# A change to a kernel

A Trainium2 kernel in raw Bass. Each change is traced through the code before it is run; then its result is given, and at the end why.

## The inputs

From the reference program:

~~~python
D_MODEL = 1024
BATCH = 1
SEQ = 256
DEPTH = 2
CHUNK = 64
GDN_HEADS = 4
GDN_DK = 128
GDN_DV = 128
CONV_K = 4
GDN_QK = GDN_HEADS * GDN_DK
GDN_V = GDN_HEADS * GDN_DV
CONV_CH = 2 * GDN_QK + GDN_V
SWA_Q_HEADS = 8
SWA_KV_HEADS = 2
SWA_HEAD_DIM = 64
SWA_Q = SWA_Q_HEADS * SWA_HEAD_DIM
SWA_KV = SWA_KV_HEADS * SWA_HEAD_DIM
WINDOW = 128
WINDOW_CHUNKS = WINDOW // CHUNK
ROT_DIM = SWA_HEAD_DIM // 4
ROPE_THETA = 500000.0
D_FF = 3584
N_EXPERTS = 8
TOP_K = 2
EPS = 1e-6
IN_SPLITS = (GDN_QK, GDN_QK, GDN_V, GDN_V, GDN_HEADS, GDN_HEADS,
             SWA_Q, SWA_KV, SWA_KV, D_MODEL, D_MODEL)
IN_WIDTH = sum(IN_SPLITS)
kernel_name = "hybrid_gdn_swa_moe_block"
~~~

The reference program's inputs, by name, type and shape:

~~~text
x: float32 [1, 256, 1024]
c: float32 [1, 1024]
positions: int32 [1, 256]
ada_w: float32 [2, 1024, 6144]
ada_b: float32 [2, 6144]
norm_mix_w: float32 [2, 1024]
norm_ffn_w: float32 [2, 1024]
w_in: float32 [2, 1024, 4872]
conv_w: float32 [2, 4, 1536]
a_log: float32 [2, 4]
dt_bias: float32 [2, 4]
gdn_norm_w: float32 [2, 128]
sinks: float32 [2, 8]
w_a_out: float32 [2, 512, 1024]
w_b_out: float32 [2, 512, 1024]
w_mix_out: float32 [2, 1024, 1024]
ffn_w_gate: float32 [1, 1024, 3584]
ffn_w_up: float32 [1, 1024, 3584]
ffn_w_down: float32 [1, 3584, 1024]
router_w: float32 [1, 1024, 8]
router_b: float32 [1, 8]
moe_w_gate: float32 [1, 8, 1024, 3584]
moe_w_up: float32 [1, 8, 1024, 3584]
moe_w_down: float32 [1, 8, 3584, 1024]
final_norm_w: float32 [1024]
~~~

## The kernel

This version passes the check below. Parts that the changes do not touch are left out, as marked.

~~~python
import math
from contextlib import ExitStack
import numpy as np
import concourse.bass as bass
from concourse import mybir
F32 = mybir.dt.float32
F32R = mybir.dt.float32r
BF16 = mybir.dt.bfloat16
I32 = mybir.dt.int32
ALU = mybir.AluOpType
ACT = mybir.ActivationFunctionType
AX = mybir.AxisListType
P = 128
# ... lines 14 to 17 left out
def build_program(nc, x, c, positions, ada_w, ada_b, norm_mix_w, norm_ffn_w, w_in, conv_w, a_log,
                  dt_bias, gdn_norm_w, sinks, w_a_out, w_b_out, w_mix_out, ffn_w_gate, ffn_w_up,
                  ffn_w_down, router_w, router_b, moe_w_gate, moe_w_up, moe_w_down, final_norm_w, out):
    D = x.shape[2]
    T = x.shape[1]
    L = ada_w.shape[0]
    KO = D // P
    TB = T // P
# ... lines 26 to 33 left out
    E = moe_w_gate.shape[1]
    FC = F // 512
    ROT = DH // 4
    HALF = ROT // 2
# ... lines 38 to 89 left out
    u_of = {k: n for n, (k, _) in enumerate(units)}
    split_keys = [k for k, pe_ in units if pe_]
    s_of = {k: n for n, k in enumerate(split_keys)}
# ... lines 93 to 96 left out
    for s, k in enumerate(split_keys):
# ... lines 98 to 113 left out
    mp = {k: n for n, k in enumerate(moe_units)}
    assert len(moe_units) == MU
    turned_after = {(mp[("d", f - 1, 0)] if f else mp[("g", 1, 0)]): f for f in range(FC)}
    def k_rows(ap):
        return ap.rearrange("(k p) n -> p k n", p=P)
    def unit_dram(key):
        kind, l = key[0], key[1]
        if kind == "ada":
            q, kh = key[2:]
            return k_rows(ada_w[l, kh * 512:(kh + 1) * 512, q * 512:(q + 1) * 512]), 4
        if kind == "qkvz":
            return k_rows(w_in[l, :, key[2] * 256:(key[2] + 1) * 256]), 8
        if kind == "swq":
            return k_rows(w_in[l, key[2] * 512:(key[2] + 1) * 512, C_SWA:C_SWA + 512]), 4
        if kind == "swkv":
            return k_rows(w_in[l, :, C_SWA + 512:C_SWA + 768]), 8
        if kind == "gate":
            return k_rows(w_in[l, :, C_GATE + key[2] * 256:C_GATE + (key[2] + 1) * 256]), 8
        if kind == "wa":
            return k_rows(w_a_out[l, :, key[2] * 512:(key[2] + 1) * 512]), 4
        if kind == "mix":
            cc, kh = key[2:]
            return k_rows(w_mix_out[l, kh * 512:(kh + 1) * 512, cc * 512:(cc + 1) * 512]), 4
        if kind in ("fg", "fu"):
            w = ffn_w_gate if kind == "fg" else ffn_w_up
            return k_rows(w[0, :, l * 256:(l + 1) * 256]), 8
        assert kind == "fd"
        return k_rows(ffn_w_down[0, l * 256:(l + 1) * 256, :]), 2
    ctx = ExitStack()
    with ctx:
        def sb(name, shape, dt=F32, where=ctx):
            return where.enter_context(nc.sbuf_tensor(name, shape, dt))
# ... lines 146 to 151 stand in the diff
        xs = sb("xs", [P, TB, D])
        hT_hi = sb("hT_hi", [P, KO, T], F32R)
        hT_lo = sb("hT_lo", [P, KO, T], F32R)
        ident = sb("ident", [P, P])
        ones = sb("ones", [P, P])
        incl_blk = sb("incl_blk", [P, P])
# ... lines 158 to 169 left out
        eps_c = sb("eps_c", [P, 1])
        one_c = sb("one_c", [P, 1])
        w_ba = sb("w_ba", [P, L, KO, 2 * H])
        w_router = sb("w_router", [P, KO, E])
        head_rows = sb("head_rows", [P, 3 * L * H])
        sink_rows = sb("sink_rows", [P, L, NQH])
        rb_row = sb("rb_row", [P, E])
# ... lines 177 to 183 left out
        meta = sb("meta", [P, 4], I32)
# ... lines 185 to 191 left out
        def wk(at, *shape):
            n = int(np.prod(shape))
            v = work[:, at:at + n]
# ... lines 195 to 199 left out
        m_xn = wk(0, TB, D)
# ... lines 201 to 204 left out
        pos_i = wk(14848, 2 * TB)[:, 0:TB].bitcast(I32)
# ... lines 206 to 228 left out
        X = wk(8192, TB * H, P)
# ... lines 230 to 240 left out
        m_gt = wk(12032, D)
# ... lines 242 to 246 left out
        f_xn = sb("f_xn", [P, TB, D], F32, gf)
# ... lines 248 to 252 left out
        f_gt = sb("f_gt", [P, D], F32, gf)
        f_dg = sb("f_dg", [P, KO, P], F32, gf)
        gf.close()
        ge = ExitStack()
        e_xn = sb("e_xn", [P, TB, D], F32, ge)
        e_tmp = sb("e_tmp", [P, KO, T], F32, ge)
        e_acc = sb("e_acc", [P, TB, D], F32, ge)
        e_xf = sb("e_xf", [P, KO, P], F32, ge)
        xg_hi = sb("xg_hi", [P, KO, P], F32R, ge)
        xg_lo = sb("xg_lo", [P, KO, P], F32R, ge)
        e_g = [sb(f"e_g{i}", [P, 512], F32, ge) for i in range(2)]
        e_h = [sb(f"e_h{i}", [P, 512], F32, ge) for i in range(2)]
        h_hi = [sb(f"h_hi{i}", [P, 4, P], F32R, ge) for i in range(2)]
# ... lines 266 to 271 stand in the diff
        fw_row = sb("fw_row", [P, D], F32, ge)
        upper = sb("upper", [P, P], F32, ge)
        slots = sb("slots", [P, P], F32, ge)
        lg = sb("lg", [P, 12, TB, E], F32, ge)
        rsm = sb("rsm", [P, 24, E], F32, ge)
        slot_of = sb("slot_of", [P, TB, E + 4], F32, ge)
        wt_of = sb("wt_of", [P, TB, E + 4], F32, ge)
        cur = sb("cur", [P, 4, TB], F32, ge)
        metaf = sb("metaf", [P, 4], F32, ge)
        ge.close()
# ... lines 282 to 291 left out
        dve_c = sem("dve_chain")
# ... lines 293 to 305 left out
        xn_s = sem("xn_ready")
# ... lines 307 to 382 left out
        logit_ps = sem("logits_in_psum")
# ... lines 384 to 387 left out
        route_s = sem("routing_ready")
        p_s = sem("perm_ready")
        ga_ps = sem("gather_in_psum")
        ga_s = sem("gather_read")
        xgh_s = sem("xg_hi_ready")
        xg_s = sem("xg_ready")
        pw_s = sem("weighted_perm_ready")
        pwt_ps = sem("weighted_perm_turned")
        pwt_s = sem("weighted_perm_T_ready")
        ms_s = sem("expert_silu")
        mh_s = sem("expert_hidden")
        mt_ps = sem("expert_hidden_turned")
        mhh_s = sem("expert_hidden_hi")
# ... lines 401 to 407 stand in the diff
        SETUP_B = 16 * (7 + TB)
        landed_at, level = [], [0] * RING
        for u, (key, _) in enumerate(units):
            level[u % RING] += 16 * (G if key[0] == "wb" else 1)
            landed_at.append(level[u % RING])
# ... lines 413 to 425 left out
        def _(sp):
# ... lines 427 to 455 left out
            for u in range(RING):
                load(u)
                if u == 2:
                    sp.dma_start(xs[:], x[0].rearrange("(b p) d -> p b d", p=P)).then_inc(x_in, 16)
# ... lines 460 to 477 left out
            def expert_loads(item, e):
                for n, (kind, fc, half) in enumerate(moe_units):
                    sp.wait_ge(taken, U0 + n - RING + 1 + item * MU)
                    slot = n % RING
                    if kind == "d":
                        src = moe_w_down[0, e, fc * 512 + half * 256:fc * 512 + (half + 1) * 256, :]
                        k = 2
                    else:
                        w = moe_w_gate if kind == "g" else moe_w_up
# ... lines 487 to 490 left out
            with sp.Fori(0, E) as e:
                expert_loads(e, e)
            sp.wait_ge(route_s, 1)
            n_items = sp.value_load(meta[0:1, 0:1], min_val=E, max_val=E + 3)
            with sp.If(n_items > E):
                with sp.Fori(E, n_items) as item:
                    e = sp.value_load(meta[0:1, bass.ds(item - (E - 1), 1)], min_val=0, max_val=E - 1)
                    expert_loads(item, e)
            sp.dma_start(fw_row[:], final_norm_w.partition_broadcast(P)).then_inc(fin_s, 16)
            for tb in range(TB):
                sp.wait_ge(out_s, tb + 1)
                sp.dma_start(out[0, tb * P:(tb + 1) * P, :], e_acc[:, tb, :]).then_inc(stored, 16)
            sp.wait_ge(stored, 16 * TB)
        @block.gpsimd
        def _(pool):
            n_chain = [0]
            def link(ins):
                n_chain[0] += 1
                ins.then_inc(pool_c, 1)
                pool.wait_ge(pool_c, n_chain[0])
# ... lines 511 to 514 left out
            pool.memset(eps_c[:], EPS)
            pool.memset(one_c[:], 1.0)
            link(pool.memset(pick[:], 0.0))
            pool.memset(pick[:, NQ - 1:NQ], 1.0)
            link(pool.memset(ones[:], 1.0))
            link(pool.memset(ident[:], 0.0))
            pool.affine_select(out=ident[:], in_=ident[:], compare_op=ALU.not_equal, fill=1.0, base=0,
                               pattern=[[-1, P]], channel_multiplier=1).then_inc(consts, 1)
            for k in range(2):
                for i in range(HALF):
                    ins = pool.memset(invf[:, k * HALF + i:k * HALF + i + 1],
                                      float(np.float32(ROPE_THETA) ** np.float32(-2.0 * i / ROT)))
# ... lines 527 to 554 left out
            for l in range(L):
                pool.wait_ge(sw_s, 6 * (l + 1))
                cs = [rope[:, :, i, :].unsqueeze(2).to_broadcast([P, TB, 10, HALF]) for i in range(2)]
                x1, x2 = a_qk[:, :, :, 0:HALF], a_qk[:, :, :, HALF:ROT]
                pr = [a_rt[:, i, :].rearrange("p (t h e) -> p t h e", t=TB, h=10) for i in range(4)]
                pool.tensor_tensor(pr[0], x1, cs[1], ALU.mult)
                pool.tensor_tensor(pr[1], x2, cs[0], ALU.mult)
                pool.tensor_tensor(pr[2], x2, cs[1], ALU.mult)
                link(pool.tensor_tensor(pr[3], x1, cs[0], ALU.mult))
# ... lines 564 to 575 stand in the diff
            def link(ins):
                n_chain[0] += 1
                ins.then_inc(act_c, 1)
                act.wait_ge(act_c, n_chain[0])
            done = [0]
            def hi(u_wait, ring_slot, buf, free):
# ... lines 582 to 595 left out
            def ada_copy(n, bank):
                act.wait_ge(ada_sum, n)
                act.copy(ada_rows[0:NQ, :], ps[bank][0:NQ, :]).then_inc(ada_row, 1)
            def norm(m, tmp, ready):
                act.activation(stat[:, 15:16], one_c[:], ACT.Sqrt)
                for tb in range(TB):
                    act.wait_ge(*ready[tb])
                    act.activation(tmp[:, tb * 4:(tb + 1) * 4, :].rearrange("p a b -> p (a b)"), xs[:, tb, :],
                                   ACT.Square, accum_out=stat[:, tb:tb + 1]).then_inc(ssq, 1)
                act.wait_ge(ssq, 2 * m + 2)
                act.activation(stat[:, 2:4], stat[:, 0:2], ACT.Sqrt, bias=eps_c[:, 0:1],
                               scale=1.0 / D).then_inc(rstd_s, 1)
# ... lines 608 to 613 left out
            for l in range(L):
# ... lines 615 to 650 left out
                for j in range(4):
                    act.wait_ge(l2_ps, 4 * l + j + 1)
                    act.activation(rinv[:, 2 * j:2 * j + 2, :].rearrange("p a b -> p (a b)"), ps[4 + j][:],
                                   ACT.Ln, bias=eps_c[:, 0:1]).then_inc(ln_s, 1)
# ... lines 655 to 661 left out
                act.activation(gb[:, 4], gb[:, 4], ACT.Ln, bias=one_c[:, 0:1]).then_inc(beta_e, 1)
# ... lines 663 to 705 left out
                exp_map(4, [X[:, tb * H:(tb + 1) * H, :] for tb in range(TB)], 6)
# ... lines 707 to 717 left out
                for n in range(NCH):
                    rows = slice((n % 2) * CHUNK, (n % 2 + 1) * CHUNK)
# ... lines 720 to 735 left out
                for n in range(2):
                    act.activation(o_r[:, 2 * n:2 * n + 2, :].rearrange("p a b -> p (a b)"), ps[4 + n][:],
                                   ACT.Ln, bias=eps_c[:, 0:1], scale=1.0 / DK).then_inc(ln2_s, 1)
# ... lines 739 to 772 left out
            act.activation(lg[:, 8, :, 0:1], lg[:, 8, :, 0:1], ACT.Exp).then_inc(lge_s, 1)
            act.wait_ge(gt_ps, 4)
            act.copy(e_gt[:, 0:512], ps[0][:])
            act.copy(e_gt[:, 512:1024], ps[1][:]).then_inc(gt_s, 1)
            act.wait_ge(ga_s, 2)
            act.copy(xg_hi[:], e_xf[:]).then_inc(xgh_s, 1)
            act.copy(stat[:, 9:10], one_c[:]).then_inc(ms_s, 1)
# ... lines 780 to 786 stand in the diff
            with act.Fori(0, n_items) as i:
                def split(p):
                    act.wait_ge(landed[p % RING],
                                16 * (MU // RING) * i + (level[p % RING] + 16 * (p // RING + 1)))
                    act.wait_ge(split_used, MU * i + (S0 + p - NS_MOE + 1))
# ... lines 792 to 795 left out
                for p, (kind, fc, half) in enumerate(moe_units):
                    if p + 2 < MU:
                        split(p + 2)
                    if kind == "g" and half == 1:
                        act.wait_ge(split_used, MU * i + (S0 + p + 1))
                        act.wait_ge(mh_s, FC * i + max(fc, 1))
                        act.activation(e_g[fc % 2][:], ps[2 * (fc % 2)][:], ACT.Silu).then_inc(ms_s, 1)
                    f = turned_after.get(p)
                    if f is not None:
                        act.wait_ge(mt_ps, FC * i + (f + 2))
                        act.wait_ge(split_used, MU * i + (S0 + (mp[("d", f - 2, 1)] + 1 if f >= 2 else 0)))
                        act.copy(h_hi[f % 2][:].rearrange("p a b -> p (a b)"), ps[4][:]).then_inc(mhh_s, 1)
                    if (kind, fc, half) == ("d", FC - 2, 1):
                        act.wait_ge(ga_s, 2 * i + 4)
                        act.wait_ge(split_used, MU * i + (S0 + mp[("u", FC - 1, 1)] + 1))
                        act.copy(xg_hi[:], e_xf[:]).then_inc(xgh_s, 1)
            copy_y(n_items)
            norm(4, e_tmp, [(xf_s, TB + tb + 1) for tb in range(TB)])
        @block.tensor
        def _(pe):
# ... lines 816 to 828 left out
            def ada_piece(l, q, bank, first, last):
                pe.wait_ge(taken, u_of[("ada", l, q, 1)] + 1)
                pe.matmul(ps[bank][0:NQ, :], pick[:, NQ - 1 - q:2 * NQ - 1 - q], ada_acc[:, (NQ * l + q) % 2, :],
                          start=first, stop=last).then_inc(ada_sum if last else ada_used, 1)
            def ada_turn(n, bank):
                pe.wait_ge(ada_row, n)
                for t in range(4):
                    ins = pe.transpose(ps[bank][:, NQ * t:NQ * (t + 1)], ada_rows[0:NQ, t * P:(t + 1) * P],
                                       ident[0:NQ, 0:NQ])
                ins.then_inc(ada_ps, 1)
            def tokens(tb):
                return slice(tb * P, (tb + 1) * P)
            def turn_x(m, xn):
                pe.wait_ge(xn_s, 2 * m + 2)
                for kp in range(4):
                    for k in range(2):
                        for tb in range(TB):
                            ins = pe.transpose(ps[4 + kp][:, k * T + tb * P:k * T + (tb + 1) * P],
                                               xn[:, tb, (2 * kp + k) * P:(2 * kp + k + 1) * P], ident[:])
                    ins.then_inc(xnT, 1)
            def one_block(key, bank, t, m=None):
                wh, wl = parts(key, KO)
                for ko in range(KO):
                    if m is not None and t == 0 and ko % 2 == 0:
                        pe.wait_ge(h_s, 4 * m + ko // 2 + 1)
                    ins = by_channel(ps[bank][:, t * T:(t + 1) * T], wh[:, ko, t * P:(t + 1) * P],
                                     wl[:, ko, t * P:(t + 1) * P], hT_hi[:, ko, :], hT_lo[:, ko, :],
                                     ko == 0, ko == KO - 1)
                if t == 1:
                    ins.then_inc(split_used, 1)
            def two_blocks(key, bank, m=None):
                for t in range(2):
                    one_block(key, bank, t, m)
            def gate_row(n, dg, banks):
                pe.wait_ge(gtd_s, n)
                for k in range(2):
                    ins = pe.matmul(ps[banks[k]][:], ones[:],
# ... lines 866 to 869 left out
            pe.transpose(ps[0][:, 0:P], prm_a, ident[:])
            pe.transpose(ps[0][:, P:2 * P], prm_b, ident[:]).then_inc(prm_t, 1)
            for l in range(L):
# ... lines 873 to 883 left out
                def l2(j):
                    pe.wait_ge(sq_s, 4 * l + j + 1)
                    pe.matmul(ps[4 + j][:], ones[:], sq[j % 2], start=True, stop=True).then_inc(l2_ps, 1)
# ... lines 887 to 903 left out
                for kh in range(2):
                    wh, wl = parts(("swq", l, kh), 4)
                    for tb in range(TB):
                        for kk in range(4):
                            ko = 4 * kh + kk
# ... lines 909 to 1110 left out
                for n in range(2):
                    ins = pe.matmul(ps[4 + n][:], ones[:], o_sq[:, 2 * n:2 * n + 2, :].rearrange("p a b -> p (a b)"),
# ... lines 1113 to 1125 left out
                for kh in range(2):
                    pe.wait_ge(y_s, 2 * l + kh + 1)
                    for cc in range(2):
                        wh, wl = parts(("mix", l, cc, kh), 4)
                        for tb in range(TB):
                            for kk in range(4):
                                ko = 4 * kh + kk
                                ins = by_token(ps[2 * cc + tb][:], hT_hi[:, ko, tokens(tb)], hT_lo[:, ko, tokens(tb)],
                                               wh[:, kk, :], wl[:, kk, :], ko == 0, ko == KO - 1)
# ... lines 1135 to 1137 left out
                if l == 0:
                    turn_x(1, f_xn)
                    def f_down(i):
                        wh, wl = parts(("fd", i), 2)
                        pe.wait_ge(fhl_s, i + 1)
                        for tb in range(TB):
                            for hf in range(2):
                                for ft in range(2):
                                    cs = slice(hf * 512, (hf + 1) * 512)
                                    ins = by_token(ps[4 + 2 * tb + hf][:], f_hi[i % 2][:, ft, tokens(tb)],
                                                   f_lo[i % 2][:, ft, tokens(tb)], wh[:, ft, cs], wl[:, ft, cs],
# ... lines 1149 to 1165 left out
                    gate_row(2, f_dg, (2, 3))
                    f_down(2 * FC - 1)
            turn_x(3, e_xn)
            for ko in range(KO):
                if ko % 2 == 0:
                    pe.wait_ge(hmod, 4 * 3 + ko // 2 + 1)
# ... lines 1172 to 1178 stand in the diff
            ins.then_inc(logit_ps, 1)
            gate_row(4, e_xf, (0, 1))
# ... lines 1181 to 1187 stand in the diff
            def gather(piece, done, bank=5):
                if done is not None:
                    pe.wait_ge(ga_s, done)
                for k in range(4):
                    for tb in range(TB):
                        ko = 4 * piece + k
# ... lines 1194 to 1211 stand in the diff
                for p, (kind, fc, half) in enumerate(moe_units):
                    b = p % NS_MOE
                    pe.wait_ge(taken, MU * i + (U0 + p + 1))
                    if kind in "gu":
                        if p == 0:
                            pe.wait_ge(xg_s, i + 1)
                        if half == 0:
                            pe.wait_ge(ms_s if kind == "g" else mh_s, FC * i + max(fc, 1))
                        wh, wl = (w[b][:].rearrange("p (k n) -> p k n", k=4) for w in (w_hi, w_lo))
                        bank = ps[2 * (fc % 2) + (kind == "u")]
                        for kk in range(4):
                            ko = 4 * half + kk
                            ins = by_token(bank[:], xg_hi[:, ko, :], xg_lo[:, ko, :], wh[:, kk, :], wl[:, kk, :],
                                           ko == 0, ko == KO - 1)
                    else:
                        if half == 0:
                            pe.wait_ge(mhl_s, FC * i + (fc + 2))
                            if fc == 0:
                                pe.wait_ge(y_c, 2 * i + 2)
                        wh, wl = (w[b][:].rearrange("p (k n) -> p k n", k=2) for w in (w_hi, w_lo))
                        for hf in range(2):
                            for ft in range(2):
                                f = 2 * half + ft
                                cs = slice(hf * 512, (hf + 1) * 512)
                                ins = by_token(ps[6 + hf][:], h_hi[fc % 2][:, f, :], h_lo[fc % 2][:, f, :],
# ... lines 1237 to 1244 stand in the diff
                        pe.wait_ge(mhl_s, FC * i + (f + 1))
                        for k in range(4):
# ... lines 1247 to 1263 stand in the diff
                pe.matmul(ps[k][:], e_pwT[:, tokens(tb)], e_y[:, hf * 512:(hf + 1) * 512],
                          start=True, stop=True).then_inc(cb_ps, 1)
        @block.vector
        def _(dve):
            n_chain = [0]
            def mark(ins):
                n_chain[0] += 1
                ins.then_inc(dve_c, 1)
                return n_chain[0]
            def link(ins):
                dve.wait_ge(dve_c, mark(ins))
            def f32(t):
                return t.bitcast(F32)
            def wide(ap, shape, axis):
                return ap.unsqueeze(axis).to_broadcast(shape)
            done = [0]
            def take(u):
# ... lines 1281 to 1300 left out
                for kk in range(4):
# ... lines 1302 to 1304 left out
                    else:
                        ins = dve.scalar_tensor_tensor(acc, w[:, kk, :], ck, acc, ALU.mult, ALU.add)
# ... lines 1307 to 1319 left out
            def norm(m, xn):
                dve.wait_ge(rstd_s, m + 1)
                link(dve.reciprocal(stat[:, 4:6], stat[:, 2:4]))
                for tb in range(TB):
                    dve.tensor_scalar(xn[:, tb, :], xs[:, tb, :], stat[:, 4 + tb:5 + tb], None,
                                      ALU.mult).then_inc(xn_s, 1)
            def modulate(m, tmp, parts=True):
                l, which = divmod(m, 2)
                w_at = (COL_NF if which else COL_NM) + l * KO
                link(dve.scalar_tensor_tensor(wsc[:], adac[:, l, (1 + 3 * which) * KO:(2 + 3 * which) * KO], 1.0,
                                              cols[:, w_at:w_at + KO], ALU.add, ALU.mult))
                def low(kp):
                    dve.wait_ge(h_hi_s, 4 * m + kp + 1)
                    two = slice(2 * kp, 2 * kp + 2)
                    dve.tensor_tensor(hT_lo[:, two, :], tmp[:, two, :], f32(hT_hi[:, two, :]),
                                      ALU.subtract).then_inc(h_s, 1)
                for kp in range(4):
                    dve.wait_ge(xnT, 4 * m + kp + 1)
                    for k in range(2):
                        ko = 2 * kp + k
                        sh = 3 * which * KO + ko
                        ins = dve.tensor_scalar(tmp[:, ko, :], ps[4 + kp][:, k * T:(k + 1) * T], wsc[:, ko:ko + 1],
                                                adac[:, l, sh:sh + 1], ALU.mult, ALU.add)
# ... lines 1343 to 1347 left out
            def gate_diag(n, l, v, dg):
                dve.tensor_tensor(dg, wide(ident[:], [P, KO, P], 1),
                                  wide(adac[:, l, v * KO:(v + 1) * KO], [P, KO, P], 2), ALU.mult).then_inc(gtd_s, 1)
# ... lines 1351 to 1382 left out
            def ada_columns(n, l, bank, q0, q1):
                dve.wait_ge(ada_ps, n)
                dve.tensor_tensor(adac[:, l, 4 * q0:4 * q1].rearrange("p (q t) -> p q t", t=4),
                                  ps[bank][:, 0:48].rearrange("p (t q) -> p q t", t=4)[:, q0:q1],
                                  cols[:, COL_AB + 48 * l + 4 * q0:COL_AB + 48 * l + 4 * q1]
                                  .rearrange("p (q t) -> p q t", t=4), ALU.add).then_inc(ada_s, 1)
# ... lines 1389 to 1391 left out
            for l in range(L):
# ... lines 1393 to 1402 left out
                for j in range(6):
# ... lines 1404 to 1420 left out
                    at = [0, 0]
                    for tap in range(CTAPS):
                        for t in range(2):
# ... lines 1424 to 1427 left out
                            else:
                                dve.wait_ge(dve_c, at[t])
# ... lines 1430 to 1454 left out
                def evacuate(tb):
                    keys, per = P * (tb + 1), 4 // (tb + 1)
                    am, sm = (am0, am1)[tb], smax[:, tb]
                    for n in range(NQH // per):
                        t = T_SCORE[tb] + n
                        dve.wait_ge(att_ps, NTASK * l + t + 1)
                        dve.scalar_tensor_tensor(a_s[tb][:, n * per:(n + 1) * per, :],
                                                 ps[t % 4][:].rearrange("p (h k) -> p h k", h=per), float(DH) ** -0.5,
                                                 wide(am[:], [P, per, keys], 1), ALU.mult, ALU.add).then_inc(att_d, 1)
# ... lines 1464 to 1519 left out
                dve.tensor_tensor(X, eye, U, ALU.subtract).then_inc(inv0, 1)
                ahead(("gate", l, 1), 0)
                for lev in range(1, 6):
                    for tb in range(TB):
# ... lines 1524 to 1527 left out
                        dve.tensor_tensor(U[:, heads, :], ps[4 + tb][:].rearrange("p (h c) -> p h c", h=H),
                                          wide(lev_mask[:, lev, :], [P, H, P], 1), ALU.mult).then_inc(u_s, 1)
# ... lines 1530 to 1546 left out
                for n in range(NCH):
# ... lines 1548 to 1556 left out
                    if n < NCH - 1:
# ... lines 1558 to 1561 left out
                        else:
                            dve.wait_ge(st_s, 3 * l + n)
                            for h in range(H):
                                ins = dve.scalar_tensor_tensor(after[:, h, :], state[:, h, :], egl[:, h, n:n + 1],
                                                               ps[6][:, h * P:(h + 1) * P], ALU.mult, ALU.add)
# ... lines 1567 to 1569 left out
                def gated(br, cc, banks, to):
                    product((("wa", "wb")[br], l, cc), 0)
                    for n in range(2):
                        got = ps[banks[n]][:].rearrange("p (a b) -> p a b", a=2)
                        gate = gate_sb[:, 8 * br + 4 * cc + 2 * n:8 * br + 4 * cc + 2 * n + 2, :]
                        ins = dve.tensor_tensor(to[:, 2 * n:2 * n + 2, :], got, gate, ALU.mult)
# ... lines 1576 to 1595 left out
                for cc in range(2):
                    half = slice(4 * cc, 4 * cc + 4)
# ... lines 1598 to 1601 left out
                    dve.tensor_tensor(y_sum[:, half, :], y_sum[:, half, :], y_tmp, ALU.add).then_inc(y_sum_s, 1)
# ... lines 1603 to 1606 left out
                for cc in range(2):
                    cs = slice(cc * 512, (cc + 1) * 512)
                    for tb in range(TB):
# ... lines 1610 to 1614 left out
                        link(dve.tensor_tensor(m_xt[:, 2 * cc + tb, :], ps[2 * cc + tb][:], m_gt[:, cs], ALU.mult))
                        dve.tensor_tensor(xs[:, tb, cs], xs[:, tb, cs], m_xt[:, 2 * cc + tb, :],
                                          ALU.add).then_inc(mix_s, 1)
# ... lines 1618 to 1620 left out
                if l == 0:
# ... lines 1622 to 1639 left out
                    for tb in range(TB):
# ... lines 1641 to 1644 left out
                        for hf in range(2):
                            cs = slice(hf * 512, (hf + 1) * 512)
                            ins = dve.tensor_tensor(f_xn[:, tb, cs], ps[4 + 2 * tb + hf][:], f_gt[:, cs], ALU.mult)
                        link(ins)
                        dve.tensor_tensor(xs[:, tb, :], xs[:, tb, :], f_xn[:, tb, :], ALU.add).then_inc(xf_s, 1)
                    ahead(("qkvz", 1, 0), 0)
                    dve.wait_ge(xf_s, TB)
            norm(3, e_xn)
# ... lines 1653 to 1663 stand in the diff
                                   wide(rb_row[:], by_tok, 1), ALU.add))
            def first_max(src, top, dst):
                link(dve.tensor_reduce(top, src, AX.X, ALU.max))
                link(dve.tensor_tensor(lg[:, 1], src, top.to_broadcast(by_tok), ALU.is_equal))
                link(dve.tensor_tensor(lg[:, 1], lg[:, 1], wide(rsm[:, 0, :], by_tok, 1), ALU.mult))
                link(dve.tensor_reduce(lg[:, 10, :, 0:1], lg[:, 1], AX.X, ALU.max))
                link(dve.tensor_tensor(dst, lg[:, 1], lg[:, 10, :, 0:1].to_broadcast(by_tok), ALU.is_equal))
            top1, top2 = lg[:, 5, :, 0:1], lg[:, 11, :, 0:1]
            first_max(lg[:, 0], top1, lg[:, 2])
            link(dve.scalar_tensor_tensor(lg[:, 3], lg[:, 2], NEG, lg[:, 0], ALU.mult, ALU.add))
            first_max(lg[:, 3], top2, lg[:, 4])
            dve.tensor_tensor(lg[:, 6], lg[:, 2], lg[:, 4], ALU.add).then_inc(sel_s, 1)
            dve.tensor_tensor(lg[:, 8, :, 0:1], top2, top1, ALU.subtract).then_inc(lg_s, 1)
            dve.wait_ge(lge_s, 1)
            link(dve.tensor_scalar(lg[:, 9, :, 0:1], lg[:, 8, :, 0:1], 1.0, None, ALU.add))
            link(dve.reciprocal(lg[:, 9, :, 1:2], lg[:, 9, :, 0:1]))
            link(dve.tensor_tensor(lg[:, 9, :, 2:3], lg[:, 9, :, 1:2], lg[:, 8, :, 0:1], ALU.mult))
            dve.tensor_tensor(lg[:, 1], lg[:, 2], lg[:, 9, :, 1:2].to_broadcast(by_tok), ALU.mult)
            link(dve.tensor_tensor(lg[:, 3], lg[:, 4], lg[:, 9, :, 2:3].to_broadcast(by_tok), ALU.mult))
            link(dve.tensor_tensor(wt_of[:, :, 0:E], lg[:, 1], lg[:, 3], ALU.add))
            dve.wait_ge(sel_s, 1)
            dve.wait_ge(pos_ps, 1)
# ... lines 1686 to 1692 stand in the diff
                    ins = dve.tensor_scalar(e_p[:, tb, :], slots[:], cur[:, 0, tb:tb + 1], None, ALU.is_equal)
                ins.then_inc(p_s, 1)
            def weighted_perm(item, n):
                dve.tensor_copy(cur[:, 1, :].unsqueeze(2), slot_of[:, :, bass.ds(item, 1)])
                dve.tensor_copy(cur[:, 2, :].unsqueeze(2), wt_of[:, :, bass.ds(item, 1)]).then_inc(cur_s, 1)
                dve.wait_ge(cur_s, n)
                for tb in range(TB):
                    ins = dve.tensor_scalar(e_pw[:, tb, :], slots[:], cur[:, 1, tb:tb + 1], cur[:, 2, tb:tb + 1],
                                            ALU.is_equal, ALU.mult)
                ins.then_inc(pw_s, 1)
            def gathered(piece, n, bank=5):
                dve.wait_ge(ga_ps, n)
                for k in range(4):
                    ko = 4 * piece + k
                    ins = dve.tensor_scalar(e_xf[:, ko, :], ps[bank][:, k * P:(k + 1) * P], wsc[:, ko:ko + 1],
                                            adac[:, 1, 3 * KO + ko:3 * KO + ko + 1], ALU.mult, ALU.add)
                ins.then_inc(ga_s, 1)
# ... lines 1710 to 1724 stand in the diff
                link(dve.tensor_tensor(rsm[:, 3, e + 1:e + 2], rsm[:, 3, e:e + 1], rsm[:, 2, e:e + 1], ALU.add))
            link(dve.scalar_tensor_tensor(metaf[:, 0:1], rsm[:, 3, E - 1:E], float(E), rsm[:, 2, E - 1:E],
                                          ALU.add, ALU.add))
            gathered(0, 1)
            for j in range(3):
                one = rsm[:, 4 + j, :]
                link(dve.scalar_tensor_tensor(one, rsm[:, 3, :], float(j), rsm[:, 2, :], ALU.is_equal, ALU.mult))
                link(dve.tensor_tensor(rsm[:, 7 + j, :], one, slots[:, 0:E], ALU.mult))
                link(dve.tensor_reduce(metaf[:, 1 + j:2 + j], rsm[:, 7 + j, :], AX.X, ALU.add))
            dve.tensor_copy(meta[:], metaf[:]).then_inc(route_s, 1)
            gathered(1, 2, 4)
            gathered_low(1)
            for j in range(3):
                one = rsm[:, 4 + j, :]
                link(dve.scalar_tensor_tensor(lg[:, 1], slot_of[:, :, 0:E], -float(P), wide(one, by_tok, 1),
                                              ALU.add, ALU.mult))
# ... lines 1741 to 1746 stand in the diff
                def low(p):
                    dve.wait_ge(hi_ready, MU * i + (S0 + p + 1))
                    dve.tensor_tensor(w_lo[p % NS_MOE][:], ring[:, p % RING, :], f32(w_hi[p % NS_MOE][:]),
                                      ALU.subtract).then_inc(taken, 1)
                low(0)
                low(1)
# ... lines 1753 to 1765 stand in the diff
                        dve.wait_ge(mt_ps, FC * i + max(fc, 1))
                        dve.tensor_tensor(e_h[fc % 2][:], e_g[fc % 2][:], ps[2 * (fc % 2) + 1][:],
                                          ALU.mult).then_inc(mh_s, 1)
                    f = turned_after.get(p)
                    if f is not None:
                        dve.wait_ge(mhh_s, FC * i + (f + 1))
                        dve.tensor_tensor(h_lo[f % 2][:].rearrange("p a b -> p (a b)"), ps[4][:],
# ... lines 1773 to 1802 stand in the diff
            link(dve.reciprocal(stat[:, 4:6], stat[:, 2:4]))
            dve.wait_ge(fin_s, 16)
            for tb in range(TB):
                dve.scalar_tensor_tensor(e_acc[:, tb, :], xs[:, tb, :], stat[:, 4 + tb:5 + tb], fw_row[:],
                                         ALU.mult, ALU.mult).then_inc(out_s, 1)
# ... lines 1808 to 1810 left out
def kernel(**inputs):
# ... lines 1812 to 1815 left out
    for name in INPUTS:
        a = np.ascontiguousarray(inputs[name])
        arrays[f"in_{name}_dram"] = a
        args.append(nc.dram_tensor(f"in_{name}_dram", a.shape, mybir.dt.from_np(a.dtype),
                                   kind="ExternalInput").ap())
    shape = tuple(inputs["x"].shape)
    args.append(nc.dram_tensor("out_dram", shape, F32, kind="ExternalOutput").ap())
# ... lines 1823 to 1825 left out
~~~

## The check

Each version is built for the chip and then run in the instruction-level simulator with its race detector on. The run must end, and the outputs must be finite and agree with the reference within bounds. A version can fail by a data race, a semaphore race, a deadlock, NaN or inf, wrong values, a read of memory that it has not written, or a refusal by the build. The simulator fills memory that was never written with NaN and refuses most reads of bytes that still belong to an earlier tile.

## Change 1, to the kernel above

~~~diff
--- before.py
+++ after.py
@@ -146,6 +146,8 @@
         def sem(name):
             return ctx.enter_context(nc.semaphore(name))
         ps = [ctx.enter_context(nc.psum_tensor(f"bank{b}", [P, 512], F32)) for b in range(8)]
+        h_rows = nc.dram_tensor("h_rows", (T, D), F32, kind="Internal").ap()
+        y_rows = nc.dram_tensor("y_rows", (2 * T + P, D), F32, kind="Internal").ap()
         ring = sb("ring", [P, RING, UW])
         w_hi = [sb(f"w_hi{i}", [P, UW], F32R) for i in range(NS_MIX)]
         w_lo = [sb(f"w_lo{i}", [P, UW], F32R) for i in range(NS_MIX)]
@@ -266,6 +268,12 @@
         h_lo = [sb(f"h_lo{i}", [P, 4, P], F32R, ge) for i in range(2)]
         e_y = sb("e_y", [P, D], F32, ge)
         e_p = sb("e_p", [P, TB, P], F32, ge)
+        tok_c = sb("tok_c", [P, TB, 4], F32, ge)
+        next_of = sb("next_of", [P, TB, E + 4], F32, ge)
+        rows_f = sb("rows_f", [P, 8], F32, ge)
+        spent = sb("spent", [P, 4], F32, ge)
+        g_idx = sb("g_idx", [P, 1], I32, ge)
+        s_idx = sb("s_idx", [P, 1], I32, ge)
         e_pw = sb("e_pw", [P, TB, P], F32, ge)
         e_pwT = sb("e_pwT", [P, T], F32, ge)
         e_gt = sb("e_gt", [P, D], F32, ge)
@@ -401,7 +409,15 @@
         mhl_s = sem("expert_hidden_lo")
         y_c = sem("expert_out_copied")
         cb_ps = sem("combine_in_psum")
-        cb_s = sem("combined")
+        e_zero = sem("expert_rows_cleared")
+        h_out = sem("token_rows_stored")
+        ix_ps = sem("slot_rows_in_psum")
+        ix_s = sem("slot_rows_ready")
+        pg_s = sem("row_move_begun")
+        sx_s = sem("scatter_rows_ready")
+        xr_in = sem("token_rows_landed")
+        yr_out = sem("expert_rows_stored")
+        sum_in = sem("expert_rows_landed")
         fin_s = sem("final_rows_ready")
         stored = sem("stored")
         SETUP_IN = 16 * (2 * L + 4)
@@ -564,12 +580,38 @@
                 pool.tensor_tensor(x1, pr[0], pr[1], ALU.subtract)
                 pool.tensor_tensor(x2, pr[2], pr[3], ALU.add).then_inc(rot_s, 1)
             pool.wait_ge(mix_s, 4 * L)
-            for t in (e_acc, e_y, slot_of, wt_of):
+            pool.memset(e_acc[:], 0.0).then_inc(e_zero, 1)
+            for t in (e_y, slot_of, wt_of, next_of):
                 pool.memset(t[:], 0.0)
-            pool.memset(e_pwT[:], 0.0).then_inc(pwt_s, 1)
+            pool.memset(tok_c[:], 1.0)
+            pool.wait_ge(e_zero, 1)
+            for k in range(2):
+                pool.dma_start(y_rows[k * T:(k + 1) * T].rearrange("(b p) d -> p b d", p=P),
+                               e_acc[:]).then_inc(yr_out, 16)
             link(pool.memset(upper[:], 1.0))
             pool.affine_select(out=upper[:], in_=upper[:], compare_op=ALU.is_ge, fill=0.0, base=-1,
                                pattern=[[1, P]], channel_multiplier=-1).then_inc(upper_s, 1)
+            pool.wait_ge(xn_s, 2 * 3 + 2)
+            pool.dma_start(h_rows.rearrange("(b p) d -> p b d", p=P), e_xn[:]).then_inc(h_out, 16)
+            pool.wait_ge(h_out, 16)
+            pool.wait_ge(ga_ps, 2)
+            pool.wait_ge(route_s, 1)
+            n_items = pool.value_load(meta[0:1, 0:1], min_val=E, max_val=E + 3)
+            with pool.Fori(0, n_items) as i:
+                pool.wait_ge(y_c, 2 * i + 2)
+                pool.wait_ge(sx_s, i + 1)
+                pool.tensor_tensor(spent[:, 0:1], eps_c[:], one_c[:], ALU.add).then_inc(pg_s, 1)
+                pool.indirect_dma_start(y_rows, bass.IndirectOffsetOnAxis(ap=s_idx[:], axis=0),
+                                        e_y[:], None).then_inc(yr_out, 16)
+                pool.wait_ge(ix_s, i + 2)
+                pool.tensor_tensor(spent[:, 1:2], eps_c[:], one_c[:], ALU.add).then_inc(pg_s, 1)
+                pool.indirect_dma_start(e_xn[:, 0, :], None, h_rows,
+                                        bass.IndirectOffsetOnAxis(ap=g_idx[:], axis=0)).then_inc(xr_in, 16)
+            pool.wait_ge(xr_in, 16 * n_items)
+            pool.wait_ge(yr_out, 16 * n_items + 32)
+            pool.tensor_tensor(spent[:, 2:3], eps_c[:], one_c[:], ALU.add)
+            for k, to in enumerate((e_acc, e_xn)):
+                pool.dma_start(to[:], y_rows[k * T:(k + 1) * T].rearrange("(b p) d -> p b d", p=P)).then_inc(sum_in, 16)
         @block.scalar
         def _(act):
             n_chain = [0]
@@ -780,7 +822,7 @@
             act.wait_ge(route_s, 1)
             n_items = act.value_load(meta[0:1, 0:1], min_val=E, max_val=E + 3)
             def copy_y(i):
-                act.wait_ge(cb_ps, 4 * i + 1)
+                act.wait_ge(yr_out, 16 * i + 32)
                 act.wait_ge(split_used, S0 + MU * i)
                 for n in range(2):
                     act.copy(e_y[:, n * 512:(n + 1) * 512], ps[6 + n][:]).then_inc(y_c, 1)
@@ -1172,7 +1214,8 @@
                 ins = pe.matmul(ps[2][0:E, 0:T], w_router[:, ko, :], e_tmp[:, ko, :], start=ko == 0, stop=ko == KO - 1)
             ins.then_inc(logit_ps, 1)
             pe.wait_ge(upper_s, 1)
-            pe.matmul(ps[3][:, 0:P], ones[:], upper[:], start=True, stop=True).then_inc(logit_ps, 1)
+            pe.matmul(ps[3][:, 0:P], ones[:], upper[:], start=True, stop=True)
+            pe.matmul(ps[3][:, P:P + 2], upper[:], ones[:, 0:2], start=True, stop=True).then_inc(logit_ps, 1)
             pe.wait_ge(lgr_s, 1)
             for tb in range(TB):
                 ins = pe.transpose(ps[2][:, E * tb:E * (tb + 1)], e_y[0:E, tokens(tb)], ident[0:E, 0:E])
@@ -1181,7 +1224,7 @@
             pe.wait_ge(sel_s, 1)
             sel = [lg[:, 6, tb, :] for tb in range(TB)]
             pe.matmul(ps[5][:, 0:E], upper[:], sel[0], start=True, stop=True).then_inc(mt_ps, 1)
-            pe.matmul(ps[5][:, E:2 * E], ones[:], sel[0], start=True, stop=False).then_inc(cb_ps, 1)
+            pe.matmul(ps[5][:, E:2 * E], ones[:], sel[0], start=True, stop=False)
             pe.matmul(ps[5][:, E:2 * E], upper[:], sel[1], start=False, stop=True)
             pe.matmul(ps[5][:, 2 * E:3 * E], ones[:], sel[0], start=True, stop=False)
             pe.matmul(ps[5][:, 2 * E:3 * E], ones[:], sel[1], start=False, stop=True).then_inc(pos_ps, 1)
@@ -1194,18 +1237,20 @@
                         ins = pe.matmul(ps[bank][:, k * P:(k + 1) * P], e_xn[:, tb, ko * P:(ko + 1) * P],
                                         e_p[:, tb, :], start=tb == 0, stop=tb == TB - 1)
                 ins.then_inc(ga_ps, 1)
-            def combine(i, k):
-                tb, hf = divmod(k, 2)
-                if k == 0:
-                    pe.wait_ge(y_c, 2 * i + 2)
-                    pe.wait_ge(pwt_s, i + 1)
-                    pe.wait_ge(ga_s, 2 * i + 2)
-                pe.wait_ge(cb_s, 4 * i + (k + 1))
-                pe.matmul(ps[5][:], e_pwT[:, tokens(tb)], e_y[:, hf * 512:(hf + 1) * 512],
-                          start=True, stop=True).then_inc(cb_ps, 1)
+            def slot_rows(j, bank):
+                for tb in range(TB):
+                    ins = pe.matmul(ps[bank][:, 0:4], e_p[:, tb, :], tok_c[:, tb, :],
+                                    start=tb == 0, stop=tb == TB - 1)
+                ins.then_inc(ix_ps, 1)
+            def turn_rows(piece):
+                for k in range(4):
+                    ko = 4 * piece + k
+                    ins = pe.transpose(ps[5][:, k * P:(k + 1) * P], e_xn[:, 0, ko * P:(ko + 1) * P], ident[:])
+                ins.then_inc(ga_ps, 1)
             pe.wait_ge(p_s, 1)
             gather(0, None)
             gather(1, None, 4)
+            slot_rows(0, 3)
             pe.wait_ge(route_s, 1)
             n_items = pe.value_load(meta[0:1, 0:1], min_val=E, max_val=E + 3)
             with pe.Fori(0, n_items) as i:
@@ -1237,8 +1282,6 @@
                                                wh[:, ft, cs], wl[:, ft, cs], fc == 0 and f == 0,
                                                fc == FC - 1 and f == 3)
                     ins.then_inc(split_used, 1)
-                    if p < 4:
-                        combine(i, p)
                     f = turned_after.get(p)
                     if f is not None:
                         pe.wait_ge(mh_s, FC * i + (f + 2))
@@ -1247,17 +1290,22 @@
                             ins = pe.transpose(ps[4][:, k * P:(k + 1) * P], e_h[f % 2][:, k * P:(k + 1) * P], ident[:])
                         ins.then_inc(mt_ps, 1)
                     if p == mp[("g", 2, 0)]:
-                        pe.wait_ge(pw_s, i + 1)
-                        pe.wait_ge(cb_s, 4 * i + 5)
-                        for tb in range(TB):
-                            ins = pe.transpose(ps[5][:, tb * P:(tb + 1) * P], e_pw[:, tb, :], ident[:])
-                        ins.then_inc(pwt_ps, 1)
-                    if p == mp[("g", 4, 0)]:
                         pe.wait_ge(p_s, i + 2)
-                        pe.wait_ge(pwt_s, i + 2)
-                        gather(0, 2 * i + 2)
-                    if p == mp[("g", 4, 1)]:
-                        gather(1, 2 * i + 3)
+                        pe.wait_ge(ga_s, 2 * i + 2)
+                        slot_rows(i + 1, 5)
+                    if p == mp[("g", 5, 0)]:
+                        pe.wait_ge(xr_in, 16 * i + 16)
+                        pe.wait_ge(ix_s, i + 2)
+                        turn_rows(0)
+                    if p == mp[("g", 5, 1)]:
+                        pe.wait_ge(ga_s, 2 * i + 3)
+                        turn_rows(1)
+            pe.wait_ge(pw_s, 1)
+            pe.wait_ge(ga_s, 2 * n_items + 2)
+            for tb in range(TB):
+                ins = pe.transpose(ps[5][:, tb * P:(tb + 1) * P], e_pw[:, tb, :], ident[:])
+            ins.then_inc(pwt_ps, 1)
+            pe.wait_ge(pwt_s, 1)
             pe.wait_ge(y_c, 2 * n_items + 2)
             for k in range(4):
                 tb, hf = divmod(k, 2)
@@ -1653,11 +1701,16 @@
             gate_diag(4, 1, 5, e_xf[:])
             modulate(3, e_tmp, False)
             by_tok = [P, TB, E]
+            spare, spare_n = rsm[:, 20, 0:1], rsm[:, 21, 0:1]
             dve.wait_ge(logit_ps, 1)
             dve.wait_ge(upper_s, 1)
             dve.tensor_copy(e_y[0:E, 0:T], ps[2][0:E, 0:T]).then_inc(lgr_s, 1)
             dve.wait_ge(logit_ps, 2)
             dve.tensor_copy(slots[:], ps[3][:, 0:P])
+            for tb in range(TB):
+                dve.tensor_scalar(tok_c[:, tb, 0:1], ps[3][:, P:P + 1], float(tb * P), None, ALU.add)
+            dve.tensor_scalar(spare, ps[3][:, P:P + 1], float(2 * T), None, ALU.add)
+            dve.tensor_scalar(spare_n, ps[3][:, P:P + 1], -1.0, -float(2 * T), ALU.mult, ALU.add)
             link(dve.tensor_scalar(rsm[:, 0, :], ps[3][:, 0:E], -1.0, float(E), ALU.mult, ALU.add))
             dve.wait_ge(logit_ps, 3)
             link(dve.tensor_tensor(lg[:, 0], ps[2][:, 0:TB * E].rearrange("p (t e) -> p t e", t=TB),
@@ -1686,7 +1739,9 @@
             link(dve.scalar_tensor_tensor(lg[:, 1], ps[5][:, 0:TB * E].rearrange("p (t e) -> p t e", t=TB), 1.0,
                                           lg[:, 6], ALU.add, ALU.mult))
             link(dve.tensor_scalar(slot_of[:, :, 0:E], lg[:, 1], -1.0, None, ALU.add))
+            link(dve.tensor_scalar(next_of[:, :, 0:E], lg[:, 4], float(T), None, ALU.mult))
             def perm(item, n):
+                dve.tensor_copy(tok_c[:, :, 2:3], next_of[:, :, bass.ds(item, 1)])
                 dve.tensor_copy(cur[:, 0, :].unsqueeze(2), slot_of[:, :, bass.ds(item, 1)]).then_inc(cur_s, 1)
                 dve.wait_ge(cur_s, n)
                 for tb in range(TB):
@@ -1710,15 +1765,20 @@
             def gathered_low(n):
                 dve.wait_ge(xgh_s, n)
                 dve.tensor_tensor(xg_lo[:], e_xf[:], f32(xg_hi[:]), ALU.subtract).then_inc(xg_s, 1)
-            def combined(i, k):
-                tb, hf = divmod(k, 2)
-                cs = slice(hf * 512, (hf + 1) * 512)
-                dve.wait_ge(cb_ps, 4 * i + (k + 2))
-                dve.tensor_tensor(e_acc[:, tb, cs], e_acc[:, tb, cs], ps[5][:], ALU.add).then_inc(cb_s, 1)
-            for n, started in enumerate((mh_s, mhl_s, cb_s)):
+            def slot_indices(n, bank):
+                dve.wait_ge(ix_ps, n)
+                link(dve.tensor_copy(rows_f[:, 4:8], ps[bank][:, 0:4]))
+                dve.tensor_scalar(rows_f[:, 3:4], rows_f[:, 4:5], float(T - 1), None, ALU.min)
+                link(dve.scalar_tensor_tensor(rows_f[:, 0:1], rows_f[:, 5:6], spare_n, rows_f[:, 4:5],
+                                              ALU.mult, ALU.add))
+                dve.tensor_copy(g_idx[:], rows_f[:, 3:4])
+                link(dve.tensor_tensor(rows_f[:, 1:2], rows_f[:, 0:1], rows_f[:, 6:7], ALU.add))
+                dve.tensor_scalar(rows_f[:, 2:3], rows_f[:, 1:2], spare, None, ALU.add).then_inc(ix_s, 1)
+            for n, started in enumerate((mh_s, mhl_s)):
                 dve.memset(stat[:, 10 + n:11 + n], 0.0).then_inc(started, 1)
             dve.tensor_copy(rsm[:, 1, :], ps[5][:, 2 * E:3 * E])
             perm(0, 1)
+            dve.tensor_copy(s_idx[:], spare).then_inc(sx_s, 1)
             link(dve.tensor_scalar(rsm[:, 2, :], rsm[:, 1, :], float(P), None, ALU.is_gt))
             link(dve.memset(rsm[:, 3, :], 0.0))
             for e in range(E - 1):
@@ -1741,6 +1801,9 @@
                 link(dve.tensor_reduce(slot_of[:, :, E + j:E + j + 1], lg[:, 1], AX.X, ALU.add))
                 link(dve.tensor_tensor(lg[:, 3], wt_of[:, :, 0:E], wide(one, by_tok, 1), ALU.mult))
                 link(dve.tensor_reduce(wt_of[:, :, E + j:E + j + 1], lg[:, 3], AX.X, ALU.add))
+                link(dve.tensor_tensor(lg[:, 1], next_of[:, :, 0:E], wide(one, by_tok, 1), ALU.mult))
+                link(dve.tensor_reduce(next_of[:, :, E + j:E + j + 1], lg[:, 1], AX.X, ALU.add))
+            slot_indices(1, 3)
             dve.wait_ge(route_s, 1)
             n_items = dve.value_load(meta[0:1, 0:1], min_val=E, max_val=E + 3)
             with dve.Fori(0, n_items) as i:
@@ -1753,13 +1816,8 @@
                 for p, (kind, fc, half) in enumerate(moe_units):
                     if p + 2 < MU:
                         low(p + 2)
-                    if p < 4:
-                        combined(i, p)
                     if p == mp[("g", 1, 0)]:
-                        weighted_perm(i, 2 * i + 2)
-                    if p == mp[("g", 3, 0)]:
-                        dve.wait_ge(ga_ps, 2 * i + 2)
-                        perm(i + 1, 2 * i + 3)
+                        perm(i + 1, i + 2)
                     if kind == "u" and half == 1:
                         dve.wait_ge(ms_s, FC * i + (fc + 2))
                         dve.wait_ge(split_used, MU * i + (S0 + p + 1))
@@ -1773,30 +1831,40 @@
                                           f32(h_hi[f % 2][:]).rearrange("p a b -> p (a b)"),
                                           ALU.subtract).then_inc(mhl_s, 1)
                     if p == mp[("g", 2, 0)]:
-                        dve.wait_ge(pwt_ps, i + 1)
-                        dve.tensor_copy(e_pwT[:], ps[5][:, 0:T]).then_inc(pwt_s, 1)
-                    if p == mp[("g", 4, 0)]:
+                        dve.wait_ge(pg_s, 2 * i + 1)
+                        dve.wait_ge(yr_out, 16 * i + 48)
+                        dve.wait_ge(ix_s, i + 1)
+                        dve.tensor_copy(s_idx[:], rows_f[:, 2:3]).then_inc(sx_s, 1)
+                        slot_indices(i + 2, 5)
+                    if p == mp[("g", 5, 0)]:
+                        dve.wait_ge(pg_s, 2 * i + 2)
                         gathered(0, 2 * i + 3)
-                    if p == mp[("g", 4, 1)]:
+                    if p == mp[("g", 5, 1)]:
                         gathered(1, 2 * i + 4)
                     if (kind, fc, half) == ("d", FC - 2, 1):
                         gathered_low(i + 2)
+            weighted_perm(n_items - 1, n_items + 2)
             dve.wait_ge(gt_s, 4)
-            dve.wait_ge(cb_s, 4 * n_items + 1)
+            dve.wait_ge(sum_in, 32)
+            for tb in range(TB):
+                link(dve.tensor_scalar(e_acc[:, tb, :], e_acc[:, tb, :], lg[:, 9, tb, 1:2], None, ALU.mult))
+                link(dve.scalar_tensor_tensor(e_acc[:, tb, :], e_xn[:, tb, :], lg[:, 9, tb, 2:3], e_acc[:, tb, :],
+                                              ALU.mult, ALU.add))
+                link(dve.tensor_tensor(e_acc[:, tb, :], e_acc[:, tb, :], e_gt[:], ALU.mult))
+                link(dve.tensor_tensor(xs[:, tb, :], xs[:, tb, :], e_acc[:, tb, :], ALU.add))
+                if tb == 0:
+                    dve.wait_ge(pwt_ps, 1)
+                    dve.tensor_copy(e_pwT[:], ps[5][:, 0:T]).then_inc(pwt_s, 1)
             for tb in range(TB):
                 at = [0, 0]
                 for hf in range(2):
                     cs = slice(hf * 512, (hf + 1) * 512)
-                    dve.wait_ge(cb_ps, 4 * n_items + (2 * tb + hf + 2))
-                    at[hf] = mark(dve.tensor_tensor(e_acc[:, tb, cs], e_acc[:, tb, cs], ps[2 * tb + hf][:], ALU.add))
+                    dve.wait_ge(cb_ps, 2 * tb + hf + 1)
+                    at[hf] = mark(dve.tensor_tensor(e_xn[:, tb, cs], ps[2 * tb + hf][:], e_gt[:, cs], ALU.mult))
                 for hf in range(2):
                     cs = slice(hf * 512, (hf + 1) * 512)
                     dve.wait_ge(dve_c, at[hf])
-                    at[hf] = mark(dve.tensor_tensor(e_acc[:, tb, cs], e_acc[:, tb, cs], e_gt[:, cs], ALU.mult))
-                for hf in range(2):
-                    cs = slice(hf * 512, (hf + 1) * 512)
-                    dve.wait_ge(dve_c, at[hf])
-                    ins = dve.tensor_tensor(xs[:, tb, cs], xs[:, tb, cs], e_acc[:, tb, cs], ALU.add)
+                    ins = dve.tensor_tensor(xs[:, tb, cs], xs[:, tb, cs], e_xn[:, tb, cs], ALU.add)
                 ins.then_inc(xf_s, 1)
             dve.wait_ge(xf_s, 2 * TB)
             dve.wait_ge(rstd_s, 5)
~~~

### Trace

1. Hunks in order.
- DRAM: `h_rows` (T, D) and `y_rows` (2T+P, D).
- SBUF: `tok_c`, `next_of`, `rows_f`, `spent`, `g_idx`, `s_idx`, all small.
- Semaphores: `cb_s` goes; `e_zero`, `h_out`, `ix_ps`, `ix_s`, `pg_s`, `sx_s`, `xr_in`, `yr_out`, `sum_in` come.
- Pool: clears `y_rows`, stores `e_xn` to `h_rows`, loops scatter and gather over items, then loads both halves of `y_rows` into `e_acc` and `e_xn`.
- Act: `copy_y` waits on `yr_out`.
- PE: index column in bank 3; `combine` goes; `slot_rows` (banks 3, 5) and `turn_rows` (bank 5) come; one weighted transpose after the loop.
- DVE: index tables, `slot_indices`, `perm` earlier, final sum rewritten.

2. Index arithmetic. `upper[p,j]` is 1 where j > p, so `ones.T @ upper` gives j, and `upper.T @ ones[:, 0:2]` gives the partition number m in columns P and P+1. `tok_c` column 0 is m + 128·tb, columns 1 and 3 stay 1.0 and column 2 is 0 or T. For a filled slot the row is 1·(−512−p) + tok + next + (512+p) = tok + next, within 0..511. For an empty slot it is 512+p, within 512..639, and `y_rows` has 2·256+128 = 640 rows. Destination rows are distinct in one scatter, which the Trainium skill's DMA page requires.

3. Does the item after the last one index out of bounds? With n_items = 8, `perm(8)` reads column E, where every slot is 0. Slot 0 then sums all token numbers to 32640, and `min` with T−1 gives 255. The scatter row from that item is never copied to `s_idx`, because that copy belongs to the next trip. With n_items = 11 the column is 11 of 12, cleared by the Pool. In bounds.

4. Counts for the scatter. The clears bring `yr_out` to 32. At i=0 Act waits 32, copies banks 6 and 7 into `e_y` and brings `y_c` to 2; Pool waits `y_c` 2 and `sx_s` 1 (the spare rows), and `yr_out` becomes 48. DVE in ("g",2,0) waits 16·0+48, then overwrites `s_idx` with item 0's rows and raises `sx_s` to 2. At i=1 Act waits 48 before it rewrites `e_y`. At the last trip the scatter holds item n_items−2, and item n_items−1 goes through `weighted_perm`. `copy_y(n_items)` waits for all scatters. Each wait is for a complete total, so no partial DMA count is mistaken for completion.

5. Same-engine chains in `slot_indices`. Each read of `rows_f` follows a `link` covering its writer: columns 4:8 are linked; column 3 precedes a linked instruction before `g_idx` reads it; columns 0 and 1 are linked. `ix_s` is on the last instruction, and DVE is strict FIFO, so `g_idx` is done.

6. Bank 3 and bank 5. `slot_rows(0, 3)` runs after `p_s` 1, which DVE raises after its bank 3 reads. The first expert write to bank 3 is u, fc=1. Its `mh_s` wait of 1 is met early, so does DVE's `slot_indices(1, 3)` read race it? PE also waits `taken` for that unit, which comes from `low(p)` inside the loop, after that read. Covered. Bank 5: `slot_rows` waits `ga_s` 2i+2, `turn_rows(0)` waits `ix_s` i+2, and `turn_rows(1)` waits `ga_s` 2i+3. All have their readers behind them.

7. `tok_c` and `e_p` reuse: `perm(i+1)` at ("g",1,0) follows `slot_indices(i+1, ...)`, which waited `ix_ps` i+1, so PE's earlier reads are over. `cur_s`: perm(0) gives 1, n_items more perms give n_items+1, and `weighted_perm` waits n_items+2. The counts agree.

8. Deadlock: at item 0, DVE stops in ("g",2,0) for scatter 0 and for PE's `slot_rows(1, 5)`. Scatter 0 needs only `copy_y(0)`, whose call line is left out; PE already needs the same `y_c` for its first down matmul. PE at g,2,0 needs its weights and `ms_s`, served earlier. The gather then needs `ix_s` 2, raised by that DVE step, and DVE waits `pg_s` 2 only at ("g",5,0). No cycle appears.

9. `e_xn` in the loop. Gather i writes `e_xn[:, 0, :]` with `xr_in`; PE waits 16i+16 and reads it in `turn_rows` at ("g",5,0) and ("g",5,1). Is gather i+1 held off? Pool waits `ix_s` i+3, which follows `ix_ps` i+3, from `slot_rows(i+2, 5)` in PE's next trip. PE matmuls complete in program order, so the transposes are over. The first gather waits `ga_ps` 2 and `h_out` 16. Closed inside the loop.

10. `e_xn` after the loop. Pool runs `pool.wait_ge(xr_in, 16 * n_items)`, `pool.wait_ge(yr_out, 16 * n_items + 32)`, one instruction on `spent`, then `pool.dma_start(to[:], y_rows[...])` for `e_acc` and `e_xn`. The last trip, with i = 7 for n_items = 8, also gathers into `e_xn[:, 0, :]`, and PE reads it: `pe.wait_ge(xr_in, 128)` then `turn_rows(0)`, later `turn_rows(1)`. What makes the final load of `e_xn` wait for these eight transposes?
- `xr_in` 128 is the signal that releases the PE reads; it says nothing of their end.
- `yr_out` 160 is scatter 7, waited by DVE at ("g",2,0), before the transposes.
- `ix_s` 9, Pool's last wait in the loop, also comes from ("g",2,0).
- Pool's only wait on `ga_ps` is for 2, before the loop; `pg_s` runs from Pool to DVE.
No later `ix_s` wait follows on the last trip, so the closure of step 9 is absent there. The DMA writes all of `e_xn`, block 0 included, unordered with PE's reads of the same bytes.

11. Does it matter that the last gathered rows are discarded? The values would not hurt the result, but the accesses still conflict, and the detector judges order. `e_acc` is different: its only earlier reader is the clearing DMAs, complete at `yr_out` 32.

12. Final sum: DVE waits `sum_in` 32, each step is linked, and `e_pwT` is written after `pwt_ps`. Later writes to `e_xn` follow linked reads. The weights `lg[:, 9]` are not overwritten by printed lines. Values look right.

13. Weighing: arithmetic, counts and the loop's own reuse hold. The unordered pair is PE's transposes of `e_xn[:, 0, :]` in the last trip against Pool's final load into `e_xn`; it exists on every schedule, since no semaphore joins them. The forecast is a data race.

Verdict before the run: it fails with a data race (chance of passing: 12 in 100).

### Result

The version failed with a data race.

~~~text
RaceCondition: Single-core race (core 0)
READ(rows_f) without proper synchronization with prior op WRITE(rows_f) which is DVE instruction #942, but this READ is only synchronized with DVE instructions through #937.
Prior Instruction I-10118 : DVE TensorCopy wait:S[slot_rows_in_psum]>=R[DVE_tmp_10066] out=[dt.float32@rows_f_set+4:[[8, 128], [1, 4]]] in=[dt.float32@bank5_set:[[512, 128], [1, 4]]]  update:S[dve_chain]++1
Current Instruction I-10120 : DVE TensorScalarPtr wait:S[dve_chain]>=356 out=[dt.float32@rows_f_set+3:[[8, 128], [1, 1]]] in=[dt.float32@rows_f_set+4:[[8, 128], [1, 1]], 255] op0=AluOpType.min reverse0=False op1=AluOpType.bypass reverse1=False apply_transpose=False is_tensor_scalar_addr=False is_scalar_tensor_tensor=False is_tensor_tensor_scan=False negate_second_output=False 
~~~

## Trying a fix

The message names the read of `rows_f[:, 4:5]` in `slot_indices`, guarded by `dve_chain` >= 356; the unordered prior write is DVE #942, and the read is only synchronized through #937. `link` takes its count from Python's `n_chain`, fixed once for the body of `dve.Fori`, while the semaphore rises by three each trip. From the second trip the waits are already met. `slot_indices(i + 2, 5)` set this off, and step 5 missed it. The links and marks after the loop lag by the same increments. The repair uses in-loop waits that grow with `i`; a separate semaphore also leaves `dve_chain` exact after the loop. Step 10's pair is another missing order: Pool's final load of `e_xn` must wait for the last transposes, `ga_ps` at `2 * n_items + 2`.

~~~diff
--- before.py
+++ after.py
@@ -416,4 +416,5 @@
         pg_s = sem("row_move_begun")
         sx_s = sem("scatter_rows_ready")
+        rx_s = sem("slot_row_steps")
         xr_in = sem("token_rows_landed")
         yr_out = sem("expert_rows_stored")
@@ -608,4 +609,5 @@
                 pool.indirect_dma_start(e_xn[:, 0, :], None, h_rows,
                                         bass.IndirectOffsetOnAxis(ap=g_idx[:], axis=0)).then_inc(xr_in, 16)
+            pool.wait_ge(ga_ps, 2 * n_items + 2)
             pool.wait_ge(xr_in, 16 * n_items)
             pool.wait_ge(yr_out, 16 * n_items + 32)
@@ -1766,12 +1768,15 @@
                 dve.wait_ge(xgh_s, n)
                 dve.tensor_tensor(xg_lo[:], e_xf[:], f32(xg_hi[:]), ALU.subtract).then_inc(xg_s, 1)
-            def slot_indices(n, bank):
-                dve.wait_ge(ix_ps, n)
-                link(dve.tensor_copy(rows_f[:, 4:8], ps[bank][:, 0:4]))
+            def slot_indices(i, bank):
+                def step(k, ins):
+                    ins.then_inc(rx_s, 1)
+                    dve.wait_ge(rx_s, 3 * i + (3 + k))
+                dve.wait_ge(ix_ps, i + 2)
+                step(1, dve.tensor_copy(rows_f[:, 4:8], ps[bank][:, 0:4]))
                 dve.tensor_scalar(rows_f[:, 3:4], rows_f[:, 4:5], float(T - 1), None, ALU.min)
-                link(dve.scalar_tensor_tensor(rows_f[:, 0:1], rows_f[:, 5:6], spare_n, rows_f[:, 4:5],
-                                              ALU.mult, ALU.add))
+                step(2, dve.scalar_tensor_tensor(rows_f[:, 0:1], rows_f[:, 5:6], spare_n, rows_f[:, 4:5],
+                                                 ALU.mult, ALU.add))
                 dve.tensor_copy(g_idx[:], rows_f[:, 3:4])
-                link(dve.tensor_tensor(rows_f[:, 1:2], rows_f[:, 0:1], rows_f[:, 6:7], ALU.add))
+                step(3, dve.tensor_tensor(rows_f[:, 1:2], rows_f[:, 0:1], rows_f[:, 6:7], ALU.add))
                 dve.tensor_scalar(rows_f[:, 2:3], rows_f[:, 1:2], spare, None, ALU.add).then_inc(ix_s, 1)
             for n, started in enumerate((mh_s, mhl_s)):
@@ -1804,5 +1809,5 @@
                 link(dve.tensor_tensor(lg[:, 1], next_of[:, :, 0:E], wide(one, by_tok, 1), ALU.mult))
                 link(dve.tensor_reduce(next_of[:, :, E + j:E + j + 1], lg[:, 1], AX.X, ALU.add))
-            slot_indices(1, 3)
+            slot_indices(-1, 3)
             dve.wait_ge(route_s, 1)
             n_items = dve.value_load(meta[0:1, 0:1], min_val=E, max_val=E + 3)
@@ -1836,5 +1841,5 @@
                         dve.wait_ge(ix_s, i + 1)
                         dve.tensor_copy(s_idx[:], rows_f[:, 2:3]).then_inc(sx_s, 1)
-                        slot_indices(i + 2, 5)
+                        slot_indices(i, 5)
                     if p == mp[("g", 5, 0)]:
                         dve.wait_ge(pg_s, 2 * i + 2)
~~~

The call before the loop takes `rx_s` to 3, and trip `i` waits for 3i+4, 3i+5 and 3i+6, exactly its own three writes, so every `rows_f` read is ordered. `dve_chain` no longer moves in the loop. `ga_ps` ends at `2 * n_items + 2`, raised without help from Pool's final load, so the new wait cannot deadlock. Remaining risks are one more semaphore and a race that the early stop hid among the new DMAs and left-out lines. Chance of passing: 77 in 100.

The patched version passed the check.

The pass confirms that the indexed `rx_s` waits and Pool's added `ga_ps` wait together leave no race in the simulator; the patched version was not run on a chip. No run tested either hunk alone, so the `e_xn` hunk is not proven. The patch cures the fault. It gives up only the final loads' freedom to start before the last transposes end, and keeps the whole change. The printed code shows no other place to mend.

## Why change 1 failed

The deciding rule comes from the code: a semaphore that keeps rising, waited on at a fixed threshold, orders only the first trip. `rows_f` is new with the change. Before it, the printed loop waits of the Vector engine carried the loop index, as `perm` did with `2 * i + 3`, and no printed line called `link` in the loop.

A chip is exposed as well, though not run: the Trainium skill's VectorE page says the DRAIN does not make a same-engine read-after-write safe, and here the wait gives no protection from trip 1 on.

The trace in hindsight. The forecast of a data race was right, but by another pair than the one the run stopped on: step 10 decided it, with the final load of `e_xn`.

Step 5 is false where it says that each read of `rows_f` follows a `link` covering its writer, for columns 4:8 and for columns 0 and 1 alike: in the loop those links order only the first trip.

Step 12 is false where it says "each step is linked". With 8 items the loop raises `dve_c` by 24 but tracing counts 3, so links after the loop lag by 21 and are met early.

Step 13 is false where it says that "counts and the loop's own reuse hold", for the same reason.

Step 10's pair follows from the printed waits, but the run stopped without naming it; the patched version lacks it. Step 8 rested in part on the left-out `copy_y(0)` call.

To carry over. When a helper that waits on a trace-time count is called inside a device loop, put numbers on its wait for the second trip and for the first use after the loop. Where the semaphore keeps rising from trip to trip, a threshold that does not rise with it orders only the first trip.
